# A change to a kernel

A Trainium2 kernel in Tile. Each change is traced through the code before it is run; then its result is given, and at the end why.

## The inputs

From the reference program:

~~~python
D_MODEL = 1024
BATCH = 1
SEQ = 1024
DEPTH = 1
D_MIX = D_MODEL
D_A = D_MIX // 2
D_B = D_MIX - D_A
HEAD_DIM = 64
N_GROUPS_A = D_A // HEAD_DIM
N_GROUPS_B = D_B // HEAD_DIM
K_SHORT = 3
K_CONFORMER = 31
K_FFN = 3
D_FF = 2816
D_IN = 3 * D_A + 2 * D_B
RMS_EPS = 1e-6
LN_EPS = 1e-5
kernel_name = "hybrid_shortconv_conformer_convffn_block"
_drawn_inputs = setup_inputs
def setup_inputs(seed: int = 0) -> dict:
    key = jax.random.key(seed)
    ks = jax.random.split(key, 16)
    f32 = jnp.float32
    def nrm(k, shape, scale):
        return jax.random.normal(k, shape, f32) * scale
    return {
        "x": jax.random.normal(ks[0], (BATCH, SEQ, D_MODEL), f32),
        "norm_mix_g": 1.0 + nrm(ks[1], (DEPTH, D_MODEL), 0.05),
        "w_in": nrm(ks[2], (DEPTH, D_MODEL, D_IN), D_MODEL ** -0.5),
        "conv_a_w": nrm(ks[3], (DEPTH, K_SHORT, D_A), K_SHORT ** -0.5),
        "conv_b_w": nrm(ks[4], (DEPTH, K_CONFORMER, D_B), K_CONFORMER ** -0.5),
        "conv_b_b": nrm(ks[5], (DEPTH, D_B), 0.02),
        "ln_b_g": 1.0 + nrm(ks[6], (DEPTH, D_B), 0.05),
        "ln_b_b": nrm(ks[7], (DEPTH, D_B), 0.02),
        "w_out": nrm(ks[8], (DEPTH, D_MIX, D_MODEL), D_MIX ** -0.5),
        "norm_ffn_g": 1.0 + nrm(ks[9], (DEPTH, D_MODEL), 0.05),
        "w_gate": nrm(ks[10], (DEPTH, D_MODEL, D_FF), D_MODEL ** -0.5),
        "w_up": nrm(ks[11], (DEPTH, D_MODEL, D_FF), D_MODEL ** -0.5),
        "conv_ffn_w": nrm(ks[12], (DEPTH, K_FFN, D_FF), K_FFN ** -0.5),
        "w_down": nrm(ks[13], (DEPTH, D_FF, D_MODEL), D_FF ** -0.5),
        "norm_final_g": 1.0 + nrm(ks[14], (D_MODEL,), 0.05),
    }
def setup_inputs(seed=0):
    import zlib
    import numpy as np
    out = dict(_drawn_inputs(seed))
    spreads = {}
    factors = {'conv_b_b': 4.19, 'ln_b_b': 7.642}
    for name, (base, spread) in spreads.items():
        noise = np.random.default_rng([zlib.crc32(name.encode()), seed]).standard_normal(out[name].shape)
        drawn = base * np.exp(spread * noise) if base else spread * noise
        out[name] = __import__('jax').numpy.asarray(drawn.astype(out[name].dtype))
    for name, factor in factors.items():
        out[name] = (out[name] * factor).astype(out[name].dtype)
    return out
~~~

## The kernel

This version passes the check below. Parts that the changes do not touch are left out, as marked.

~~~python
from contextlib import ExitStack
import concourse.bass as bass
import concourse.tile as tile
from concourse import mybir
from concourse._compat import with_exitstack
F32 = mybir.dt.float32
F32R = mybir.dt.float32r
AF = mybir.ActivationFunctionType
ALU = mybir.AluOpType
PSUM = bass.MemoryType.PSUM
P = 128
S = 1024
H = 512
D = 1024
KD = D // P
D_A = 512
NJ = D_A // P
NCT = 2560 // P
NF = 2816 // P
KC = 31
RMS_EPS = 1e-6
# ... lines 22 to 28 stand in the diff
WB, TB, NWU = 4, 5, 8
UW = S + 2 * UPAD
G_MIX, G_FFN, G_FIN = 0, 8, 16
W_A = 24
W_B = W_A + 3 * NJ
B_B = W_B + KC * NJ
LN_G = B_B + NJ
LN_B = LN_G + NJ
W_F = LN_B + NJ
NCONST = W_F + 3 * NF
@with_exitstack
def block_kernel(ctx: ExitStack, tc, xT, win01, win, wout, wgate, wup, wdown, consts, outT):
    nc = tc.nc
    def open_pool(name, bufs, side="left", **kw):
        return tc.alloc_tile_pool(name=name, bufs=bufs, side=side, reuse_waits="tile", **kw)
    cpool = open_pool("const", 1)
    apool = open_pool("arena", 1)
# ... lines 46 to 58 stand in the diff
    eps_r = cpool.tile([P, 1], F32, name="eps_r")
    eps_l = cpool.tile([P, 1], F32, name="eps_l")
    R = [apool.tile([P, 8, H], F32R, name=f"r{i}") for i in range(6)]
    u = ucp.tile([P, NJ * UW], F32, name="u")
    c = ucp.tile([P, NJ * S], F32, name="c")
    rr = rrp.tile([P, 2 * S], F32, name="rr")
    h1 = [(R[0], R[1]), (R[2], R[3])]
    yA = [R[4], R[5]]
    yB = [R[0], R[1]]
    xs = [c.rearrange("p (k t) -> p k t", t=H), u[:, : 8 * H].rearrange("p (k t) -> p k t", t=H)]
    ub = [u[:, i * UW : i * UW + S] for i in range(NJ)]
    cb = [c[:, i * S : i * S + S] for i in range(NJ)]
    xr = ub[:2] + cb + ub[2:]
    r1, rsq = rr[:, :S], rr[:, S:]
    r2 = r1
    def f32(ap):
        return ap.bitcast(F32)
    def pool(out, a, b, op):
        nc.gpsimd.tensor_tensor(out=out, in0=a, in1=b, op=op)
    def minus(eng, out, a, b):
        eng.tensor_tensor(out=out, in0=a, in1=b, op=ALU.subtract)
    def col(i):
        return cst[:, i : i + 1]
    def half(ap, h):
        return ap[h] if isinstance(ap, list) else ap[:, h * H : h * H + H]
    def scratch(name):
        return tmp.tile([P, S], F32, tag="t", name=name)
    def psum():
        return [ps.tile([P, H], F32, tag="mm", name="mm") for _ in range(2)]
    def urgent():
        return tc.high_priority(offset=3000)
    order = []
    for j in range(NJ):
        order += [("in", 16 + j), ("in", 12 + j)]
    for j in range(NJ):
        order += [("in", j), ("in", 8 + j), ("in", 4 + j)]
    N_IN = len(order)
    order += 2 * [("out", dt) for dt in range(KD)]
    N_OUT = len(order)
    def w_src(key):
        return (win if key[0] == "in" else wout)[key[1]]
    def hilo():
        return [wspl.tile([P, D], F32R, tag=t, name=t) for t in ("whi", "wlo")]
    def load_raw(p, tag, src, n=D):
        t = p.tile([P, n], F32, tag=tag, name=tag)
        nc.sync.dma_start(t, src)
        return t
    def split(y, hi, lo, lo_eng):
        nc.scalar.activation(hi, y, AF.Copy)
        minus(lo_eng, lo, y, f32(hi))
    prepped = {}
    def prep(idx):
        raw = load_raw(wraw, "raw", w_src(order[idx]))
        hi, lo = hilo()
        split(raw, hi, lo, nc.gpsimd if idx >= 6 else nc.vector)
        prepped[idx] = tuple(t.rearrange("p (k m) -> p k m", m=P) for t in (hi, lo))
    nprep = [0]
    def get(idx, ahead=2):
        while nprep[0] <= min(idx + ahead, len(order) - 1):
            prep(nprep[0])
            nprep[0] += 1
        return prepped[idx]
    def mm3(out, whi, wlo, hi, lo, first, last):
        nc.tensor.matmul(out, whi, hi, start=first, stop=False)
        nc.tensor.matmul(out, whi, lo, start=False, stop=False)
        nc.tensor.matmul(out, wlo, hi, start=False, stop=last)
    def mm_half(pt, w, acts, h):
        for k in range(KD):
            mm3(half(pt, h), w[0][:, k, :], w[1][:, k, :], *acts(h, k), k == 0, k == KD - 1)
    def mm_both(outs, ws, acts, hook=None):
        n = len(ws)
        for k, (wh, wl) in enumerate(ws):
            a = [acts(h, k) for h in range(2)]
            for w, z, s0, s1 in ((wh, 0, k == 0, False), (wh, 1, False, False), (wl, 0, False, k == n - 1)):
                for h in range(2):
                    nc.tensor.matmul(outs[h], w, a[h][z], start=s0, stop=s1)
            if hook:
                hook(k)
    def mm_tile(idx, acts, hook=None):
        whi, wlo = get(idx)
        pt = psum()
        mm_both(pt, [(whi[:, k, :], wlo[:, k, :]) for k in range(KD)], acts, hook)
        return pt
    def total_parts(a, eng):
        st = stp.tile([P, S], F32R, tag="st", name="st")
        hi, lo = st[:, :H], st[:, H:]
        nc.scalar.activation(hi, a, AF.Copy)
        minus(eng, lo, a, f32(hi))
        return hi, lo
    def total_of(hi, lo):
        m = psm.tile([P, H], F32, tag="sm", name="total")
# ... lines 150 to 152 left out
    def total(a, eng):
        return total_of(*total_parts(a, eng))
# ... lines 155 to 157 left out
    def a1(h, k):
# ... lines 159 to 163 left out
    nc.vector.memset(R[5][:, 0, :].bitcast(F32), 1.0)
    wu = psm.tile([P, H], F32, tag="sm", name="wu")
    for _ in range(NWU):
        nc.tensor.matmul(wu, ones_r, R[5][:, 0, :], start=True, stop=True)
    warm = cpool.tile([P, 1], F32, name="warm")
    nc.scalar.activation(warm, eps_r, AF.Sqrt)
    def load_h1(h, k):
        hi, lo = h1[h]
        x = xs[h][:, k, :]
        nc.scalar.activation(hi[:, k, :], x, AF.Copy, scale=col(G_MIX + k))
        nc.vector.scalar_tensor_tensor(lo[:, k, :], x, col(G_MIX + k), f32(hi[:, k, :]), ALU.mult, ALU.subtract)
    acc1 = [accp.tile([P, H], F32, tag=f"acc{h}", name=f"acc1{h}") for h in range(2)]
    def sq_h1(h, k):
# ... lines 177 to 179 left out
        else:
            sq = scratch("sq")
            nc.scalar.activation(sq[:, :H], x, AF.Square)
            eng = nc.gpsimd if h == 0 or k < 3 else nc.vector
            eng.tensor_tensor(out=acc1[h], in0=acc1[h], in1=sq[:, :H], op=ALU.add)
    def stat_h1(h):
        r = half(r1, h)
        std = scratch("std")[:, :H]
        rstd(total(acc1[h], nc.vector), std, r, eps_r, D)
        pool(half(rsq, h), r, r, ALU.mult)
    w01 = []
    for i in range(2):
        w01.append([wspl.tile([P, D], F32R, tag=t, name=f"{t}{i}").rearrange("p (k m) -> p k m", m=P) for t in ("whi", "wlo")])
    nprep[0] = 2
    raw01 = rr.rearrange("p (k i m) -> p k i m", i=2, m=P)
    def load_w01(a, b):
        nc.scalar.dma_start(raw01[:, a:b], win01[:, a:b])
    def split_w01(a, b):
        for i, (hi, lo) in enumerate(w01):
# ... lines 199 to 213 left out
    with tc.manual_schedule(engines={nc.tensor.engine}):
        for h in range(2):
            for k in range(KD):
# ... lines 217 to 221 left out
                for wz, xz in ((0, 0), (0, 1), (1, 0)):
                    for pt, w in zip((pg, pv), w01):
                        nc.tensor.matmul(pt[h], w[wz][:, k, :], a1(h, k)[xz], start=k + wz + xz == 0, stop=k == KD - 1 and wz == 1)
                sq_h1(h, k)
                if h == 1 and k == 3:
                    with urgent():
                        stat_h1(0)
        def late_stat(k):
            if k == 5:
                with urgent():
                    stat_h1(1)
        pg1 = mm_tile(2, a1, late_stat)
    def uj(j, a, n):
        return u[:, j * UW + a : j * UW + a + n]
    def b_tile(j, pg, pv):
        t = scratch(f"g{j}")
        with urgent():
            for h in range(2):
                g, r = half(t, h), half(r1, h)
# ... lines 241 to 244 left out
    for j in range(NJ):
        nc.gpsimd.memset(uj(j, 0, UPAD), 0.0)
        nc.gpsimd.memset(uj(j, UPAD + S, UPAD), 0.0)
    def conv_b(j, h, dve=True):
        fin = half(cb[j], h)
        acc = psm.tile([P, H], F32, tag="sm", name="cv") if dve else fin
        for k in range(KC):
            src = uj(j, UPAD + h * H + k - KC // 2, H)
            w = col(W_B + j * KC + k)
            if k == 0:
                nc.scalar.activation(acc, src, AF.Identity, scale=w, bias=col(B_B + j))
            elif not dve:
                t = accp.tile([P, H], F32, tag=f"acc{k % 2}", name="tap")
                nc.scalar.activation(t, src, AF.Copy, scale=w)
                pool(acc, acc, t, ALU.add)
            else:
                nc.vector.scalar_tensor_tensor(fin if k == KC - 1 else acc, src, w, acc, ALU.mult, ALU.add)
# ... lines 262 to 266 left out
                if next(g, 0) == 0:
                    gens.remove(g)
    def late():
        return tc.high_priority(offset=-LATE)
    LATE = 1200
    for j in range(NJ):
        if j:
            pg = pg1 if j == 1 else mm_tile(2 * j, a1)
            pv = mm_tile(2 * j + 1, a1)
        b_tile(j, pg, pv)
        with late():
            if j == 0:
                run(conv_b(0, 0), conv_b(0, 1))
            if j == 2:
                run(conv_b(1, 0), conv_b(2, 0))
            if j == 3:
                run(conv_b(3, 0), conv_b(2, 1))
                run(conv_b(3, 1))
            if j == 1:
                run(conv_b(1, 1, False))
    for j in range(NJ):
        base = 2 * NJ + 3 * j
        ph = mm_tile(base, a1)
        m = scratch(f"m{j}")
        y = scratch(f"y{j}")
        with urgent():
            for h in range(2):
                nc.scalar.activation(half(m, h), ph[h], AF.Copy)
        pc = mm_tile(base + 1, a1)
        with urgent():
            for h in range(2):
                nc.vector.tensor_tensor(out=half(m, h), in0=pc[h], in1=half(m, h), op=ALU.mult)
            pool(m, m, rsq, ALU.mult)
            nc.scalar.activation(y, m, AF.Copy, scale=col(W_A + 3 * j + 1))
            nc.vector.scalar_tensor_tensor(y[:, 1:], m[:, : S - 1], col(W_A + 3 * j), y[:, 1:], ALU.mult, ALU.add)
            nc.vector.scalar_tensor_tensor(y[:, : S - 1], m[:, 1:], col(W_A + 3 * j + 2), y[:, : S - 1], ALU.mult, ALU.add)
            pool(y, y, r1, ALU.mult)
        pb = mm_tile(base + 2, a1)
        with urgent():
            for h in range(2):
                nc.vector.tensor_tensor(out=half(y, h), in0=pb[h], in1=half(y, h), op=ALU.mult)
                split(half(y, h), yA[h][:, j, :], yA[h][:, NJ + j, :], nc.gpsimd)
    def layernorm(h):
        cc = [half(cb[j], h) for j in range(NJ)]
        s, std = half(ub[2 * h], 0), half(ub[2 * h], 1)
        q, r = half(ub[2 * h + 1], 0), half(ub[2 * h + 1], 1)
        nc.vector.tensor_tensor(out=s, in0=cc[0], in1=cc[1], op=ALU.add)
        nc.vector.tensor_tensor(out=s, in0=s, in1=cc[2], op=ALU.add)
        nc.vector.tensor_tensor(out=s, in0=s, in1=cc[3], op=ALU.add)
        m = total(s, nc.vector)
        for j in range(NJ):
            nc.vector.scalar_tensor_tensor(cc[j], m, -1.0 / D_A, cc[j], ALU.mult, ALU.add)
            nc.scalar.activation(q if j == 0 else s, cc[j], AF.Square)
            if j:
                nc.vector.tensor_tensor(out=q, in0=q, in1=s, op=ALU.add)
        rstd(total(q, nc.vector), std, r, eps_l, D_A)
        for j in range(NJ):
            nc.vector.tensor_tensor(out=cc[j], in0=cc[j], in1=r, op=ALU.mult)
            nc.scalar.activation(cc[j], cc[j], AF.Silu, scale=col(LN_G + j), bias=col(LN_B + j))
            split(cc[j], yB[h][:, j, :], yB[h][:, NJ + j, :], nc.vector)
    def y_of(h, k):
        t, j = (yA, k) if k < NJ else (yB, k - NJ)
        return t[h][:, j, :], t[h][:, NJ + j, :]
    def out_mm(pt, e, w, h, ks):
        for k in ks:
            mm3(half(pt, e), w[0][:, k, :], w[1][:, k, :], *y_of(h, k), k == 0, k == KD - 1)
    x2d = dpool.tile([KD, P, S], F32, name="x2d")
    yd = {o: dpool.tile([P, NCH * PPC, H], F32, name=f"yd{o}") for o in OPS}
    ytail = dpool.tile([NTAIL, P, S], F32, name="ytail")
    def out_done(pt, dt, h, acc):
        x = half(xr[dt], h)
        with urgent():
            nc.vector.tensor_tensor(out=x, in0=half(pt, dt % 2), in1=x, op=ALU.add)
        nc.sync.dma_start(x2d[dt, :, h * H : h * H + H], x)
        if dt == 0:
            nc.scalar.activation(acc, x, AF.Square)
        else:
            sq = scratch("sq")
            nc.scalar.activation(sq[:, :H], x, AF.Square)
            if h == 0:
# ... lines 347 to 353 stand in the diff
        for d in ds:
            nc.vector.scalar_tensor_tensor(blk(d, h), blk(d, h), col(G_FFN + d), half(r2, h), ALU.mult, ALU.mult)
    def to_op(o, d0, h):
        for i in range(4):
            split(blk(d0 + i, h), xop[o][:, i, :], xop[o][:, 4 + i, :], nc.vector)
    def diff(d0, d1, dst, eng):
        for i in range(4):
            (da, ha), (db, hb), (dd, hd) = d0, d1, dst
            eng.tensor_tensor(out=blk(dd + i, hd), in0=blk(da + i, ha), in1=blk(db + i, hb), op=ALU.subtract)
    def stat_r2(h, acc):
        std = scratch("std")[:, :H]
        rstd(total(acc, nc.vector), std, half(r2, h), eps_r, D)
    HEAD = 4
    accs2 = [accp.tile([P, H], F32, tag=f"acc{h}", name=f"acc2{h}") for h in range(2)]
    for h in range(2):
        pts, ws = {}, {}
        def start(dt):
            ws[dt] = get(N_IN + 8 * h + dt, 0 if h == 0 and dt < HEAD else 2)
            if dt % 2 == 0:
                pts[dt // 2] = psum()
        head = HEAD if h == 0 else 0
        for dt in range(head):
            start(dt)
            out_mm(pts[dt // 2], dt % 2, ws[dt], h, range(NJ - 1))
        if h == 0:
            with urgent():
                layernorm(0)
            layernorm(1)
        for dt in range(KD):
            nc.sync.dma_start(half(xr[dt], h), xT[h, :, dt])
            if dt >= head:
                start(dt)
            out_mm(pts[dt // 2], dt % 2, ws[dt], h, range(NJ - 1 if dt < head else 0, KD))
            out_done(pts[dt // 2], dt, h, accs2[h])
            if h == 1 and dt == 1:
                stat_r2(0, accs2[0])
                norm_x(0, range(KD))
                to_op("B11", 0, 0)
                to_op("B21", 4, 0)
    def g_job(f):
        raw = load_raw(wraw, "raw", wgate[f])
        hl = hilo()
# ... lines 396 to 458 stand in the diff
                x = self.x(o, k)
                for wz, xz in ((0, 0), (0, 1), (1, 0)):
# ... lines 461 to 508 stand in the diff
    def ff_done(f, g, v):
        cc = tt()
        w = W_F + 3 * f
        nc.scalar.activation(cc, g, AF.Copy, scale=col(w + 1))
        nc.vector.scalar_tensor_tensor(cc[:, 1:], g[:, : S - 1], col(w), cc[:, 1:], ALU.mult, ALU.add)
        nc.vector.scalar_tensor_tensor(cc[:, : S - 1], g[:, 1:], col(w + 2), cc[:, : S - 1], ALU.mult, ALU.add)
        nc.scalar.activation(cc, cc, AF.Silu)
        nc.vector.tensor_tensor(out=cc, in0=v, in1=cc, op=ALU.mult)
        if f >= NF - NTAIL:
            nc.sync.dma_start(ytail[f - (NF - NTAIL)], cc)
            return
        ys[f] = cc
        if f % 2 == 0:
            return
        ye, yo, t12, t34 = ys.pop(f - 1), ys.pop(f), tt(), tt()
        pool(half(t12, 0), half(ye, 1), half(ye, 0), ALU.subtract)
        pool(half(t12, 1), half(yo, 1), half(t12, 0), ALU.subtract)
        pool(half(t34, 0), half(yo, 1), half(ye, 1), ALU.subtract)
# ... lines 527 to 587 stand in the diff
        for e in range(2):
            nc.sync.dma_start(
# ... lines 590 to 658 stand in the diff
            tw[d] = parts(sl, 0, NTAIL)
# ... lines 660 to 672 stand in the diff
    def scale(d, h):
        x = half(xf[d], h)
        nc.scalar.activation(x, x, AF.Copy, scale=col(G_FIN + d))
    def done(b, d, h):
        x = half(xf[d], h)
        nc.vector.tensor_tensor(out=x, in0=b, in1=x, op=ALU.add)
        sq = scr("sq")[:, :H] if d else accs[h]
        nc.scalar.activation(sq, x, AF.Square)
        if d:
            nc.vector.tensor_tensor(out=accs[h], in0=accs[h], in1=sq, op=ALU.add)
    def fin(d, h, a, b, eng):
        x = xf[d][:, h * H + a : h * H + b]
        eng.tensor_tensor(out=x, in0=x, in1=rf[:, h * H + a : h * H + b], op=ALU.mult)
# ... lines 686 to 697 stand in the diff
            b = bank("y")
            tail_mm(b, d, 1)
            if d == 1:
                m0 = total3(*hp)
            done(b, d, 1)
            scale(d, 1)
            if d == 0:
                hp = total3_parts(accs[0])
            if d == 1:
                std = scr("std")[:, :H]
                nc.scalar.activation(std, m0, AF.Sqrt, bias=eps_r, scale=1.0 / D)
            if d == 2:
                nc.vector.reciprocal(rf[:, :H], std)
                for dd in range(KD):
                    fin(dd, 0, 0, H, nc.gpsimd)
                    if dd % 2:
                        store(dd // 2, 0, 0, H)
        last = bank("y")
        tail_mm(last, KD - 1, 1)
        x = half(xf[KD - 1], 1)
        sq, std = scr("sq")[:, :H], scr("std")[:, :H]
        ms = []
        for a, b in PIECES:
            nc.vector.tensor_tensor(out=x[:, a:b], in0=last[:, a:b], in1=x[:, a:b], op=ALU.add)
            nc.vector.tensor_tensor(out=sq[:, a:b], in0=x[:, a:b], in1=x[:, a:b], op=ALU.mult)
            m = bank("total")
            nc.tensor.matmul(m[:, a:b], ones, accs[1][:, a:b], start=True, stop=False)
            nc.tensor.matmul(m[:, a:b], ones, sq[:, a:b], start=False, stop=True)
            ms.append(m)
        for (a, b), m in zip(PIECES, ms):
            nc.scalar.activation(std[:, a:b], m[:, a:b], AF.Sqrt, bias=eps_r, scale=1.0 / D)
            if a == 0:
                scale(KD - 1, 1)
            nc.vector.reciprocal(rf[:, H + a : H + b], std[:, a:b])
            for d0, eng in ((0, nc.vector), (4, nc.gpsimd)):
                for d in range(d0, d0 + 4):
# ... lines 734 to 740 stand in the diff
    import concourse.bacc as bacc
    from concourse.bass_utils import run_bass_kernel_spmd
    a = {k: np.asarray(v) for k, v in inputs.items()}
    def cols(w, n):
        return w.reshape(KD, P, n, P).transpose(2, 1, 0, 3).reshape(n, P, D)
    def per(v, n):
        return v.reshape(n, P).T
    def taps(w, n):
        return w.reshape(-1, n, P).transpose(2, 1, 0).reshape(P, -1)
    win = cols(a["w_in"][0], NCT)
    arrays = {
        "xT": a["x"][0].T.reshape(KD, P, 2, H).transpose(2, 1, 0, 3),
        "win01": win[[16, 12]].reshape(2, P, KD, P).transpose(1, 2, 0, 3),
        "win": win,
        "wout": cols(a["w_out"][0], KD),
        "wgate": cols(a["w_gate"][0], NF),
        "wup": cols(a["w_up"][0], NF),
        "wdown": a["w_down"][0].reshape(NF, P, KD, P).transpose(2, 1, 0, 3),
        "consts": np.concatenate(
            [
                per(a["norm_mix_g"][0], KD),
                per(a["norm_ffn_g"][0], KD),
                per(a["norm_final_g"], KD),
                taps(a["conv_a_w"][0], NJ),
                taps(a["conv_b_w"][0], NJ),
                per(a["conv_b_b"][0], NJ),
                per(a["ln_b_g"][0], NJ),
                per(a["ln_b_b"][0], NJ),
                taps(a["conv_ffn_w"][0], NF),
            ],
            axis=1,
        ),
    }
    arrays = {k: np.ascontiguousarray(v) for k, v in arrays.items()}
    nc = bacc.Bacc("TRN2", target_bir_lowering=False, num_devices=1)
    args = [nc.dram_tensor(k, v.shape, F32, kind="ExternalInput").ap() for k, v in arrays.items()]
    out = nc.dram_tensor("outT", (KD, P, S), F32, kind="ExternalOutput").ap()
    with tile.TileContext(nc, schedule_with_timeline_sim=True) as tc:
        block_kernel(tc, *args, out)
    r = run_bass_kernel_spmd(nc, [arrays], core_ids=[0])
    y = r.results[0]["outT"].reshape(D, S).T
    return np.ascontiguousarray(y)[None]
~~~

## The check

Each version is built for the chip and then run in the instruction-level simulator with its race detector on. The run must end, and the outputs must be finite and agree with the reference within bounds. A version can fail by a data race, a semaphore race, a deadlock, NaN or inf, wrong values, a read of memory that it has not written, or a refusal by the build. The simulator fills memory that was never written with NaN and refuses most reads of bytes that still belong to an earlier tile. Tile gives a tile its slot at its first write; tiles of one tag take their slots in the order in which the code first writes them, while other ready work may be reordered; a deadlock over slots is found when the kernel is built. The race detector takes semaphore waits and drains, with what follows from them, as order. Queue order serves between TensorE's matmuls and transposes, except in the row-tile case below; on another engine it does not order a compute instruction's write after an earlier compute instruction's read, whatever the distance. It also counts as data races, when nothing orders them, two engines on one PSUM bank and 32-partition quadrant, reads included; two matmuls from different row tiles of one tiling mode into one bank and quadrant; and two Pool instructions in which different Q7 cores both read or both write the same 16 partitions, the cores being counted from each operand's start partition. A wait on an engine's compute instruction covers its earlier compute instructions. Most reads of SBUF or PSUM bytes last written under another tensor's name are refused, padding included.

## Change 1, to the kernel above

~~~diff
--- before.py
+++ after.py
@@ -22,7 +22,7 @@
 LN_EPS = 1e-5
 NCH, PPC = 3, 3
 NTAIL = NF - 2 * NCH * PPC
-NHEAD = 3
+NHEAD = 4
 UPAD = 16
 PIECES = [(0, 192), (192, 384), (384, 512)]
 OPS = ("B11", "B21", "T1", "T2", "T4", "T3", "B22")
@@ -46,13 +46,13 @@
     wraw = open_pool("wraw", 2)
     wspl = open_pool("wspl", WB)
     dpool = tc.alloc_tile_pool(name="dram", bufs=1, space=bass.MemoryType.DRAM)
+    ps = open_pool("ps", 6, space=PSUM)
+    psm = open_pool("psm", 2, space=PSUM)
     ucp = open_pool("uc", 1, side="right")
+    rrp = open_pool("rr", 1, side="right")
     tmp = open_pool("tmp", TB)
     accp = open_pool("accp", 1)
     stp = open_pool("stp", 1)
-    rrp = open_pool("rr", 1)
-    ps = open_pool("ps", 6, space=PSUM)
-    psm = open_pool("psm", 2, space=PSUM)
     cst = cpool.tile([P, NCONST], F32, name="cst")
     ones = cpool.tile([P, P], F32, name="ones")
     ones_r = cpool.tile([P, P], F32R, name="ones_r")
@@ -347,7 +347,7 @@
                 pool(acc, acc, sq[:, :H], ALU.add)
             else:
                 nc.vector.tensor_tensor(out=acc, in0=acc, in1=sq[:, :H], op=ALU.add)
-    xop = {"B11": R[2], "B21": R[3], "T1": R[0], "T2": R[4], "T4": R[1], "T3": R[5]}
+    xop = {"B11": R[2], "B21": R[3], "T1": R[0], "T4": R[4], "T3": R[1], "B22": R[5]}
     def blk(d, h):
         return half(xr[d], h)
     def norm_x(h, ds):
@@ -396,63 +396,45 @@
         split(raw, *hl, nc.vector)
         return raw, hl
     gj = {f: g_job(f) for f in range(NHEAD)}
-    with urgent():
-        stat_r2(1, accs2[1])
-        norm_x(1, range(4))
-        diff((0, 1), (0, 0), (0, 0), nc.vector)
-        to_op("T1", 0, 0)
-        norm_x(1, range(4, KD))
-    for p in (psm, ps, rrp, stp, accp, tmp):
-        p.release()
-    pf = open_pool("pf", 8, space=PSUM)
-    xo6 = open_pool("xo6", 1)
-    wsum = open_pool("wsum", 2)
-    rup = open_pool("rup", 1)
-    cpy = open_pool("cpy", 2)
-    xop["B22"] = xo6.tile([P, 8, H], F32R, name="xb22")
-    with urgent():
-        diff((4, 1), (0, 0), (0, 0), nc.vector)
-        to_op("T2", 0, 0)
-        diff((0, 0), (4, 0), (4, 0), nc.gpsimd)
-        diff((4, 1), (0, 1), (0, 1), nc.gpsimd)
-        to_op("T4", 4, 0)
-        to_op("T3", 0, 1)
-        to_op("B22", 4, 1)
-    ucp.release()
-    tp = open_pool("t", 6, side="right")
-    a22p = open_pool("a22", 2, side="right")
     def parts(hl, a, n):
         return [t[:, a : a + n * P].rearrange("p (k m) -> p k m", m=P) for t in hl]
     def g_parts(hl, n):
         return {"A11": parts(hl, 0, n), "A12": parts(hl, n * P, n)}
-    def s_job(n, g, v, sums, apool22):
-        w = n * P
-        s12 = sums.tile([P, 2 * w], F32, tag="s", name="s12")
-        s34 = sums.tile([P, 2 * w], F32, tag="s", name="s34")
-        pool(s12[:, :w], v[:, :w], v[:, w : 2 * w], ALU.add)
-        pool(s12[:, w:], s12[:, :w], g[:, :w], ALU.subtract)
-        pool(s34[:, :w], g[:, :w], v[:, :w], ALU.subtract)
-        pool(s34[:, w:], g[:, w : 2 * w], s12[:, w:], ALU.subtract)
-        h12 = [t[:, : 2 * w] for t in hilo()]
-        split(s12, *h12, nc.vector)
-        h22 = [apool22.tile([P, w], F32R, tag=t, name=t) for t in ("ahi", "alo")]
-        split(v[:, w : 2 * w], *h22, nc.vector)
-        h34 = [t[:, : 2 * w] for t in hilo()]
-        split(s34, *h34, nc.vector)
-        return {
-            "S1": parts(h12, 0, n), "S2": parts(h12, w, n), "S3": parts(h34, 0, n), "S4": parts(h34, w, n),
-            "A22": parts(h22, 0, n),
-        }
+    class Sums:
+        def __init__(self, n, eng=None):
+            self.n, self.w, self.eng = n, n * P, eng or nc.gpsimd
+        def sum_of(self, a, b, op):
+            t = wsum.tile([P, H], F32, tag="s", name="s")[:, : self.w]
+            self.eng.tensor_tensor(out=t, in0=a, in1=b, op=op)
+            return t
+        def first(self, g, v):
+            w, h12 = self.w, hilo()
+            s1 = self.sum_of(v[:, :w], v[:, w : 2 * w], ALU.add)
+            self.s2 = self.sum_of(s1, g[:, :w], ALU.subtract)
+            for i, s in enumerate((s1, self.s2)):
+                split(s, *[t[:, i * w : i * w + w] for t in h12], nc.vector)
+            return {"S1": parts(h12, 0, self.n), "S2": parts(h12, w, self.n)}
+        def second(self, g, v, pool22=None):
+            w = self.w
+            h22 = [pool22.tile([P, H], F32R, tag=t, name=t) for t in ("ahi", "alo")] if pool22 else hilo()
+            split(v[:, w : 2 * w], *[t[:, :w] for t in h22], nc.vector)
+            h34 = hilo()
+            s4 = self.sum_of(g[:, w : 2 * w], self.s2, ALU.subtract)
+            s3 = self.sum_of(g[:, :w], v[:, :w], ALU.subtract)
+            for i, s in enumerate((s3, s4)):
+                split(s, *[t[:, i * w : i * w + w] for t in h34], nc.vector)
+            return {"A22": parts(h22, 0, self.n), "S3": parts(h34, 0, self.n), "S4": parts(h34, w, self.n)}
     def bank(name):
-        return pf.tile([P, H], F32, tag="b", name=name)
-    def copy_of(b, name, p):
-        t = p.tile([P, H], F32, tag="c", name=name)
+        return ps.tile([P, H], F32, tag="mm", name=name)
+    def bank2(name):
+        return psm.tile([P, H], F32, tag="sm", name=name)
+    def copy_of(b, name):
+        t = cpy.tile([P, H], F32, tag="c", name=name)
         nc.scalar.activation(t, b, AF.Copy)
         return t
     class Pair:
-        def __init__(self, n, x, emit, done, cp):
-            self.n, self.x, self.emit, self.done, self.cp = n, x, emit, done, cp
-            self.w = {}
+        def __init__(self, n, x):
+            self.n, self.x, self.w = n, x, {}
         def mul(self, out, s, o, first=True):
             w, n = self.w[s], self.n
             for k in range(n):
@@ -461,48 +443,40 @@
                     nc.tensor.matmul(
                         out, w[wz][:, k, :], x[xz], start=first and k + wz + xz == 0,
                         stop=k == n - 1 and wz == 1, skip_group_check=not first)
-        def m1(self):
+        def m1(self, copy=True):
             self.a = bank("a")
             self.mul(self.a, "A11", "B11")
+            if copy:
+                with urgent():
+                    self.after1()
+        def m2(self):
+            self.b = bank2("b")
+            self.mul(self.b, "A12", "B21")
             with urgent():
-                self.a0 = copy_of(self.a, "a0", self.cp)
-        def m2(self):
-            b = bank("b")
-            self.mul(b, "A12", "B21")
-            with urgent():
-                self.emit(0, 0, self.a0, b, ALU.add)
+                self.after2()
         def m5(self):
             self.c = bank("c")
             self.mul(self.c, "S1", "T1")
-        def rest(self):
+            with urgent():
+                self.after5()
+        def m6(self):
             self.mul(self.a, "S2", "T2", False)
             with urgent():
-                self.a1 = copy_of(self.a, "a1", self.cp)
-            d = bank("d")
-            self.mul(d, "A22", "T4")
+                self.after6()
+        def m4(self):
+            self.d = bank2("d")
+            self.mul(self.d, "A22", "T4")
+            with urgent():
+                self.after4()
+        def m7(self):
             self.mul(self.a, "S3", "T3", False)
             with urgent():
-                a2 = copy_of(self.a, "a2", self.cp)
-                self.emit(1, 1, a2, self.c, ALU.add)
-                self.emit(1, 0, a2, d, ALU.subtract)
+                self.after7()
         def m3(self):
             self.mul(self.c, "S4", "B22", False)
             with urgent():
-                self.emit(0, 1, self.a1, self.c, ALU.add)
+                self.after3()
             self.done()
-    pending = []
-    def flush():
-        if pending:
-            pending.pop().m3()
-    def step(p, begun=False):
-        if not begun:
-            p.m1()
-        flush()
-        if not begun:
-            p.m2()
-            p.m5()
-        p.rest()
-        pending.append(p)
     ys = {}
     def tt():
         return tp.tile([P, S], F32, tag="t", name="t")
@@ -527,61 +501,148 @@
         pool(half(t34, 1), half(t12, 1), half(yo, 0), ALU.subtract)
         for o, t, h in (("B11", ye, 0), ("B21", yo, 0), ("T1", t12, 0), ("T2", t12, 1), ("T3", t34, 0), ("T4", t34, 1), ("B22", yo, 1)):
             nc.sync.dma_start(yd[o][:, f // 2, :], half(t, h))
-    def ff_pair(f):
-        gv = {}
-        def emit(m, h, a, b, op):
-            if m not in gv:
-                gv[m] = tt()
-            nc.vector.tensor_tensor(out=half(gv[m], h), in0=a, in1=b, op=op)
-        p = Pair(4, lambda o, k: (xop[o][:, k, :], xop[o][:, 4 + k, :]), emit, lambda: ff_done(f, gv[0], gv[1]), cpy)
-        return p
-    def ff_sums(f, raw=None):
-        if raw is None:
-            raw = load_raw(wraw, "raw", wgate[f])
-        return s_job(4, raw, load_raw(rup, "up", wup[f]), wsum, a22p)
-    fp = [ff_pair(f) for f in range(NF)]
+    class Ffn(Pair):
+        def __init__(self, f):
+            super().__init__(4, lambda o, k: (xop[o][:, k, :], xop[o][:, 4 + k, :]))
+            self.f, self.g, self.v, self.held = f, None, None, f < NHEAD
+        def add(self, out, a, b, op=ALU.add):
+            nc.vector.tensor_tensor(out=out, in0=a, in1=b, op=op)
+        def after1(self):
+            self.a0 = copy_of(self.a, "a0")
+        def after2(self):
+            if self.held:
+                self.add(self.a0, self.a0, self.b)
+            else:
+                self.g = tt()
+                self.add(half(self.g, 0), self.a0, self.b)
+        def after5(self):
+            pass
+        def after6(self):
+            self.a1 = copy_of(self.a, "a1")
+        def after4(self):
+            pass
+        def after7(self):
+            a2 = copy_of(self.a, "a2")
+            self.v = tt()
+            self.add(half(self.v, 1), a2, self.c)
+            self.add(half(self.v, 0), a2, self.d, ALU.subtract)
+            if self.held:
+                self.g = tt()
+                nc.scalar.activation(half(self.g, 0), self.a0, AF.Copy)
+        def after3(self):
+            self.add(half(self.g, 1), self.a1, self.c)
+        def done(self):
+            ff_done(self.f, self.g, self.v)
+    fp = [Ffn(f) for f in range(NF)]
     for f in range(NHEAD):
         fp[f].w.update(g_parts(gj[f][1], 4))
+    def raw_g(f):
+        return load_raw(wraw, "raw", wgate[f])
+    def raw_u(f):
+        return load_raw(rup, "up", wup[f])
+    def ff_sums(f, raw):
+        up, s = raw_u(f), Sums(4)
+        fp[f].w.update(s.first(raw, up))
+        fp[f].w.update(s.second(raw, up, a22p))
     def ff_prep(f):
         raw, hl = g_job(f)
         fp[f].w.update(g_parts(hl, 4))
-        fp[f].w.update(ff_sums(f, raw))
-    for f in range(NHEAD):
-        fp[f].m1()
-        fp[f].m2()
-    for f in range(2):
-        fp[f].w.update(ff_sums(f))
-        fp[f].m5()
+        ff_sums(f, raw)
+    V = nc.vector
+    both = {nc.tensor.engine, V.engine}
+    with tc.manual_schedule(engines=both):
+        fp[0].m1(copy=False)
+        with urgent():
+            stat_r2(1, accs2[1])
+            norm_x(1, range(4))
+            diff((0, 1), (0, 0), (0, 0), V)
+            to_op("T1", 0, 0)
+    for p in (stp, accp, tmp):
+        p.release()
+    wsum = open_pool("wsum", 3)
+    rup = open_pool("rup", 1)
+    cpy = open_pool("cpy", 5)
+    with tc.manual_schedule(engines=both):
+        with urgent():
+            fp[0].after1()
+        fp[0].m2()
+        fp[1].m1()
+        fp[1].m2()
+        sums = [Sums(4, V), Sums(4, V)]
+        rg = [raw_g(0), raw_g(1)]
+        for f in range(2):
+            fp[f].w.update(sums[f].first(rg[f], raw_u(f)))
+        with urgent():
+            norm_x(1, range(4, KD))
+            diff((4, 1), (0, 0), (0, 0), V)
+    rrp.release()
+    xo6 = open_pool("xo6", 1)
+    xop["T2"] = xo6.tile([P, 8, H], F32R, name="xt2")
+    with tc.manual_schedule(engines=both):
+        with urgent():
+            to_op("T2", 0, 0)
+        for f in range(2, NHEAD):
+            fp[f].m1()
+            fp[f].m2()
+        for f in range(2):
+            fp[f].m5()
+        fp[0].w.update(sums[0].second(rg[0], raw_u(0)))
+        with urgent():
+            diff((0, 0), (4, 0), (4, 0), V)
+            to_op("T4", 4, 0)
+            diff((4, 1), (0, 1), (0, 1), V)
+            to_op("T3", 0, 1)
+        fp[0].m6()
+        fp[0].m4()
+        fp[1].w.update(sums[1].second(rg[1], raw_u(1)))
+        with urgent():
+            to_op("B22", 4, 1)
+    ucp.release()
+    a22p = open_pool("a22", 2, side="right")
+    tp = open_pool("t", 6, side="right")
     with tc.manual_schedule(engines={nc.tensor.engine}):
-        for f in range(NF):
-            if f == 1:
-                fp[2].w.update(ff_sums(2))
-            if f + 1 < NF and f + 1 >= NHEAD:
-                ff_prep(f + 1)
-            if f == 2:
-                flush()
-                fp[f].m5()
-            step(fp[f], f < NHEAD)
-        flush()
-    for p in (a22p, tp, cpy, rup, wsum, xo6):
-        p.release()
+        ff_sums(2, raw_g(2))
+        fp[0].m7()
+        fp[1].m6()
+        fp[1].m4()
+        fp[0].m3()
+        fp[1].m7()
+        for f in range(2, NF):
+            p = fp[f]
+            if f + 1 < NF:
+                if f + 1 < NHEAD:
+                    ff_sums(f + 1, raw_g(f + 1))
+                else:
+                    ff_prep(f + 1)
+            if f < NHEAD:
+                p.m5()
+                fp[f - 1].m3()
+            else:
+                p.m1()
+                fp[f - 1].m3()
+                p.m2()
+                p.m5()
+            p.m6()
+            p.m4()
+            p.m7()
+        fp[-1].m3()
+    xo6.release()
+    tp.release()
     xrp = open_pool("xr", 1, side="right")
     xd = [xrp.tile([P, 2, S], F32, name=f"xd{i}") for i in range(4)]
-    dsum = open_pool("dsum", 2)
-    d22 = open_pool("d22", 2)
-    dcp = open_pool("dcp", 3)
-    ysp = open_pool("ys", 2)
-    drp = open_pool("drp", 1)
+    ysp = open_pool("ys", 4)
     W3 = PPC * P
     rblocks = [R[i][:, j, :] for i in (2, 3, 0, 4, 1, 5) for j in range(8)]
     def xblock(o, k, z):
         return rblocks[OPS.index(o) * 2 * PPC + z * PPC + k]
+    def stage(src):
+        t = ysp.tile([P, H], F32, tag="ys", name="ys")
+        nc.sync.dma_start(t, src)
+        return t
     def load_ops(ch, ops):
         for o in ops:
-            t = ysp.tile([P, PPC, H], F32, tag="ys", name="ys")
-            nc.sync.dma_start(t, yd[o][:, ch * PPC : ch * PPC + PPC, :])
             for k in range(PPC):
-                split(t[:, k, :], xblock(o, k, 0), xblock(o, k, 1), nc.vector)
+                split(stage(yd[o][:, ch * PPC + k, :]), xblock(o, k, 0), xblock(o, k, 1), nc.vector)
     def load_d(p, tag, d, ch):
         t = p.tile([P, 2 * W3], F32, tag=tag, name=tag)
         f0 = 2 * PPC * ch
@@ -590,69 +651,85 @@
                 t[:, e * W3 : e * W3 + W3].rearrange("p (f m) -> p f m", m=P),
                 wdown[d, :, f0 : f0 + 2 * PPC].rearrange("p (f e) m -> p e f m", e=2)[:, e])
         return t
-    def down_prep(ch, dp):
-        raw = load_d(wraw, "raw", 2 * dp, ch)
-        hl = [t[:, : 2 * W3] for t in hilo()]
-        split(raw, *hl, nc.vector)
-        w = g_parts(hl, PPC)
-        w.update(s_job(PPC, raw, load_d(drp, "dr", 2 * dp + 1, ch), dsum, d22))
-        return w
-    def down_pair(dp, w):
-        def emit(m, h, a, b, op):
-            x = half(xd[dp][:, m, :], h)
-            pool(x, x, a, ALU.add)
-            nc.vector.tensor_tensor(out=x, in0=x, in1=b, op=op)
-        p = Pair(PPC, lambda o, k: (xblock(o, k, 0), xblock(o, k, 1)), emit, lambda: None, dcp)
-        p.w = w
-        return p
-    steps = [(ch, dp) for ch in range(NCH) for dp in range(4)]
+    class Down(Pair):
+        def __init__(self, ch, dp):
+            super().__init__(PPC, lambda o, k: (xblock(o, k, 0), xblock(o, k, 1)))
+            self.ch, self.dp = ch, dp
+        def prep1(self):
+            self.raw = load_d(wraw, "raw", 2 * self.dp, self.ch)
+            hl = [t[:, : 2 * W3] for t in hilo()]
+            split(self.raw, *hl, nc.vector)
+            self.w.update(g_parts(hl, PPC))
+        def prep2(self):
+            v, s = load_d(rup, "up", 2 * self.dp + 1, self.ch), Sums(PPC)
+            self.w.update(s.first(self.raw, v))
+            self.w.update(s.second(self.raw, v, a22p))
+        def out(self, m, h):
+            return half(xd[self.dp][:, m, :], h)
+        def add(self, m, h, b, op=ALU.add):
+            nc.vector.tensor_tensor(out=self.out(m, h), in0=self.out(m, h), in1=b, op=op)
+        def add_copy(self, m, h, t):
+            pool(self.out(m, h), self.out(m, h), t, ALU.add)
+        def after1(self):
+            self.add_copy(0, 0, copy_of(self.a, "a0"))
+        def after2(self):
+            self.add(0, 0, self.b)
+        def after5(self):
+            self.add(1, 1, self.c)
+        def after6(self):
+            self.add(0, 1, self.a)
+        def after4(self):
+            self.add(1, 0, self.d, ALU.subtract)
+        def after7(self):
+            a2 = copy_of(self.a, "a2")
+            self.add_copy(1, 1, a2)
+            self.add_copy(1, 0, a2)
+        def after3(self):
+            self.add(0, 1, self.c)
+        def done(self):
+            pass
+    couples = [[Down(ch, 2 * i + e) for e in range(2)] for ch in range(NCH) for i in range(2)]
+    def down_prep(i):
+        for p in couples[i]:
+            p.prep1()
+        for p in couples[i]:
+            p.prep2()
     with tc.manual_schedule(engines={nc.tensor.engine}):
         load_ops(0, OPS)
-        dw = {steps[0]: down_prep(*steps[0])}
-        for i, (ch, dp) in enumerate(steps):
+        down_prep(0)
+        for i, pair in enumerate(couples):
+            ch = pair[0].ch
             if ch == 0:
-                for e in range(2):
-                    nc.sync.dma_start(xd[dp][:, e, :], x2d[2 * dp + e])
-            if i + 1 < len(steps):
-                dw[steps[i + 1]] = down_prep(*steps[i + 1])
-            p = down_pair(dp, dw[ch, dp])
-            p.m1()
-            flush()
-            if dp == 0 and ch:
+                for p in pair:
+                    for e in range(2):
+                        nc.sync.dma_start(xd[p.dp][:, e, :], x2d[2 * p.dp + e])
+            for p in pair:
+                p.m1()
+            if i:
+                for p in couples[i - 1]:
+                    p.m3()
+            if ch and i % 2 == 0:
                 load_ops(ch, OPS[-1:])
-            p.m2()
-            p.m5()
-            p.rest()
-            pending.append(p)
-            if dp == 3 and ch + 1 < NCH:
+            if i + 1 < len(couples):
+                down_prep(i + 1)
+            for step in ("m2", "m5", "m6", "m4", "m7"):
+                for p in pair:
+                    getattr(p, step)()
+            if i % 2 and ch + 1 < NCH:
                 load_ops(ch + 1, OPS[:-1])
-        flush()
-    for p in (drp, ysp, dcp, d22, dsum):
-        p.release()
-    tq = open_pool("tq", 4)
-    acc3 = open_pool("acc3", 1)
-    st3 = open_pool("st3", 1)
-    yst = open_pool("yst", 2)
-    xf = [xd[d // 2][:, d % 2, :] for d in range(KD)]
-    rf = acc3.tile([P, S], F32, name="rf")
     free = rblocks[42:] + rblocks[:10]
     def yblock(h, i, z):
         return free[h * 8 + 2 * i + z]
-    for h in range(2):
+    def load_tail(h):
         for i in range(NTAIL):
-            t = yst.tile([P, H], F32, tag="y", name="y")
-            nc.sync.dma_start(t, ytail[i, :, h * H : h * H + H])
-            split(t, yblock(h, i, 0), yblock(h, i, 1), nc.vector)
-    def scr(name):
-        return tq.tile([P, S], F32, tag="t", name=name)
+            split(stage(ytail[i, :, h * H : h * H + H]), yblock(h, i, 0), yblock(h, i, 1), nc.vector)
     tw = {}
     def tail_prep(dp):
+        hl = hilo()
         for e in range(2):
             d = 2 * dp + e
             raw = wraw.tile([P, NTAIL * P], F32, tag="raw", name="rawt")
             nc.sync.dma_start(raw.rearrange("p (f m) -> p f m", m=P), wdown[d, :, NF - NTAIL :])
-            if e == 0:
-                hl = hilo()
             a = e * NTAIL * P
             sl = [t[:, a : a + NTAIL * P] for t in hl]
             split(raw, *sl, nc.vector)
@@ -660,13 +737,32 @@
     def tail_mm(b, d, h):
         for i in range(NTAIL):
             mm3(b, tw[d][0][:, i, :], tw[d][1][:, i, :], yblock(h, i, 0), yblock(h, i, 1), i == 0, i == NTAIL - 1)
+    load_tail(0)
+    tail_prep(0)
+    b0 = []
+    with tc.manual_schedule(engines={nc.tensor.engine}):
+        for d in range(2):
+            b0.append(bank("y"))
+            tail_mm(b0[d], d, 0)
+        for p in couples[-1]:
+            p.m3()
+    load_tail(1)
+    for p in (ysp, cpy, rup, wsum):
+        p.release()
+    tq = open_pool("tq", 4)
+    acc3 = open_pool("acc3", 1)
+    st3 = open_pool("st3", 1)
+    xf = [xd[d // 2][:, d % 2, :] for d in range(KD)]
+    rf = acc3.tile([P, S], F32, name="rf")
+    def scr(name):
+        return tq.tile([P, S], F32, tag="t", name=name)
     accs = [acc3.tile([P, H], F32, name=f"acc3{h}") for h in range(2)]
     def total3_parts(a):
         st = st3.tile([P, S], F32R, tag="st", name="st")
         split(a, st[:, :H], st[:, H:], nc.vector)
         return st[:, :H], st[:, H:]
     def total3(hi, lo):
-        m = bank("total")
+        m = bank2("total")
         nc.tensor.matmul(m, ones_r, hi, start=True, stop=False)
         nc.tensor.matmul(m, ones_r, lo, start=False, stop=True)
         return m
@@ -686,12 +782,14 @@
     def store(dp, h, a, b):
         src = xd[dp][:, :, h * H + a : h * H + b]
         nc.sync.dma_start(outT[2 * dp : 2 * dp + 2, :, h * H + a : h * H + b].rearrange("k p t -> p k t"), src)
-    for dp in range(4):
-        tail_prep(dp)
-        for d in (2 * dp, 2 * dp + 1):
-            b = bank("y")
-            tail_mm(b, d, 0)
-            done(b, d, 0)
+    with tc.manual_schedule(engines={nc.tensor.engine}):
+        for d in range(KD):
+            if d >= 2:
+                if d % 2 == 0:
+                    tail_prep(d // 2)
+                b0.append(bank("y"))
+                tail_mm(b0[d], d, 0)
+            done(b0[d], d, 0)
             scale(d, 0)
     with tc.manual_schedule(engines={e.engine for e in (nc.tensor, nc.vector, nc.scalar, nc.gpsimd)}):
         for d in range(KD - 1):
@@ -734,7 +832,7 @@
                     fin(d, 1, a, b, eng)
                 for dp in (d0 // 2, d0 // 2 + 1):
                     store(dp, 1, a, b)
-    for p in (yst, st3, acc3, tq, xrp, pf, dpool, wspl, wraw, apool, cpool):
+    for p in (st3, acc3, tq, xrp, a22p, psm, ps, dpool, wspl, wraw, apool, cpool):
         p.release()
 def kernel(**inputs):
     import numpy as np
~~~

### Trace

1. Hunks in order.
 - `NHEAD` 3 to 4.
 - `ps` and `psm` open early and stay to the end; `rrp` moves to the right side.
 - `xop`: T2 goes to a new `xo6` tile, B22 to R[5], T4 to R[4], T3 to R[1].
 - `Sums` replaces `s_job`; it uses `wsum` (3 slots), `hilo()` (tags whi/wlo, 4 slots) and optionally `a22p`.
 - `Pair` is split into m1..m7 with `after*` hooks, on banks "mm" (6) and "sm" (2).
 - `Ffn` holds `a0` for the first NHEAD pairs in `cpy` (tag "c", 5 slots); `tp` tag "t" keeps 6.
 - The head is reordered under `manual_schedule`, with pool releases between.
 - `Down` works in couples; `ysp` becomes [P, H] with 4 slots; the tail overlaps the last couple's m3; the final release list follows.

2. Space, in bytes per partition.
 - Base: const 960+512+512+3·32 = 2080, arena 98304, wraw 8192, wspl 32768, giving 141344.
 - Early: uc 33280, tmp 20480, accp 4096, stp 4096, rr 8192 give 211488, only moved about.
 - Head: base + 33280 + wsum 6144 + rup 4096 + cpy 10240 + xo6 16384 = 211488.
 - FFN: base + 20480 + 16384 + tp 24576 + a22 8192 = 210976.
 - Down: base + 20480 + 8192 + xr 32768 + ys 8192 = 210976.
 - Tail: base + 8192 + 32768 + tq 16384 + acc3 8192 + st3 4096 = 210976.
 - The Trainium skill's page on SBUF puts the usable space at about 208 KiB, 212992 bytes. All fit.
 - Releases are last-in first-out on each side: `rrp` before `ucp`, `xo6` before `ysp` opens, `tp` before `xrp` opens.

3. Operand algebra. T1 = (0,1)-(0,0) goes into (0,0); T2 = (4,1)-(0,0) overwrites it after `to_op("T1", 0, 0)`; T4 = (0,0)-(4,0) follows `to_op("T2", 0, 0)`; T3 = (4,1)-(0,1); B22 is (4,1), untouched. B21 was taken by `to_op("B21", 4, 0)` before (4,0) is overwritten. The values agree with the removed lines.

4. PSUM. In the head, `a` of pairs 0..3 takes 4 "mm" banks and `c` of pairs 0 and 1 takes 2, six in all. Pair 2's `c` comes after `fp[0].m7()` in TensorE order, which frees `a` of pair 0 once `after7` has run. For couples: 2 `c` held plus 2 new `a`, the old `a` having been freed by m7, which fits. `b` and `d` pass through the 2 "sm" banks, with each reader right behind. Accumulating on after a copy (`first=False`) keeps the bits that m1 set: the PSUM page says that ScalarE and VectorE accesses do not clear them and permits a synchronised read in the middle of a group. The counts close, provided `after7` can run.

5. The whi/wlo slots, 4. g0..g3 fill them. h12(0) follows fp[0].m2, h12(1) follows fp[1].m2, and A22(0) and h34(0) follow m2 of pairs 2 and 3. A22(1) takes the slot that `fp[0].m6()` frees, and h34(1) the one that `fp[0].m4()` frees. h12(2) follows fp[1].m6 or m4. h34(3) needs fp[1].m3, which in TensorE order stands after fp[2].m5 and so needs only h12(2). No cycle here.

6. `wsum`, 3 slots: s1(0)=A, s2(0)=B, s1(1)=C, s2(1)=A once s1(0) has been split, s4(0)=C, s3(0)=B after s4(0) has read s2(0). It closes. `wraw` holds rg[0] and rg[1] until `second`; raw_g(2) takes rg[0]'s slot. `rup` gets four separate loads, each freed after its reads.

7. `cpy`, 5 slots, tag "c": can the copies of the four heads fill it? The code's first writes run:
 - `after1` of fp[0], `self.a0 = copy_of(self.a, "a0")`: slot 1.
 - `after1` of fp[1], fp[2], fp[3]: slots 2, 3, 4, all before any m6, because `for f in range(2, NHEAD)` precedes `fp[0].m6()`.
 - `after6` of fp[0], `self.a1 = copy_of(self.a, "a1")`: slot 5.
 - `after7` of fp[0], `a2 = copy_of(self.a, "a2")`: a sixth tile.

8. Which of the five can be freed before a2(0) is written? With `held` true for f < 4, `after2` only does `self.add(self.a0, self.a0, self.b)` in place, so each a0 lives until its own `after7`: `nc.scalar.activation(half(self.g, 0), self.a0, AF.Copy)`. a1(0) lives until `self.add(half(self.g, 1), self.a1, self.c)` in `after3`.
 - a0(1) needs fp[1].after7, whose own a2(1) comes later in tag "c" than a2(0). Its g(1) also follows v(0) and g(0) in tag "t".
 - a0(2) and a0(3) are later still.

9. Could a0(0)'s reader be moved ahead of a2(0)? ScalarE is not under manual order in that last block (`engines={nc.tensor.engine}`), so as plain work it could. But it is the first write of g(0), a `tt()` tile with tag "t". The code writes v first: `self.v = tt()` and `self.add(half(self.v, 1), a2, self.c)`, then `self.g = tt()`. Tiles of one tag get their first write in code order, so g(0) waits for v(0), and v(0)'s first write reads a2(0). The chain is: a2(0) needs a slot; the slot needs a0(0) or a1(0) read; both readers write g(0); g(0) waits for v(0); v(0) reads a2(0). That is a cycle.

10. Does a spare `tp` slot break it? `tp` has 6 free slots, but the order of first writes rather than the count holds g(0). Does a1(0)'s reader come first another way? `after3` writes half of the same g(0), and follows fp[0].m7 and m3. No exit. With three heads, a0 ×3 + a1 + a2 would make exactly 5; here 4 + 1 + 1 = 6 against `open_pool("cpy", 5)`.

11. Remaining places. `Down`: copies a0 and a2 go straight into `pool` adds on already loaded `xd` tiles, so `cpy` drains freely. `after5` reads `c` before m3 adds to it, as required. The tail's `yblock(0, ...)` uses rblocks 42..47, 0 and 1, whereas the last m3 reads B22 at 36..41: no overlap. All `pool` operands are in SBUF.

12. Weighing. Nothing before the head FFN pairs fails in the printed lines. The cycle over the `cpy` slots depends on neither timing nor data, since the four a0 tiles and a1(0) precede a2(0) in tag order on every schedule. The build should find that a2(0) can never get a slot. Forecast: deadlock at build.

Verdict before the run: it deadlocks (chance of passing: 5 in 100).

### Result

The version deadlocked.

~~~text
DeadlockException: Deadlock detected!
Tile a2_2904 (needed by I-2905, InstActivation from kernel.py::433) is waiting for a slot of tag 'c' of pool 'cpy' (bufs=5); all of that tag's slots are held by a0_2582, a0_2611, a0_2692, a0_2721, a1_2815.
Tile up_3101 (needed by I-3102, InstDMACopy from kernel.py::104) is waiting for a slot of tag 'up' (without tag= or offset=, a tile's tag is its name) of pool 'rup' (bufs=1); all of that tag's slots are held by up_2978.
Tile raw_3205 (needed by I-3206, InstDMACopy from kernel.py::104) is waiting for a slot of tag 'raw' (without tag= or offset=, a tile's tag is its name) of pool 'wraw' (bufs=2); all of that tag's slots are held by raw_2976, raw_3095.
Tile whi_2980 (needed by I-2986, InstActivation from kernel.py::107) is waiting for a slot of tag 'whi' (without tag= or offset=, a tile's tag is its name) of pool 'wspl' (bufs=4); all of that tag's slots are held by whi_2769, whi_2836, whi_2868, whi_2882.
Tile s_2998 (needed by I-2999, InstTensorTensor from kernel.py::408) is waiting for a slot of tag 's' (without tag= or offset=, a tile's tag is its name) of pool 'wsum' (bufs=3); all of that tag's slots are held by s_2982, s_2984, s_2996.
If the tiles on a line above must be live at the same time, raise bufs= for their tag or give some of them another tag.
  line 876, in kernel: with tile.TileContext(nc, schedule_with_timeline_sim=True) as tc:
~~~

## Trying a fix

Steps 7 to 10 found this: a2_2904 is pair 0's a2; a0_2582, a0_2611, a0_2692 and a0_2721 are the four held a0, a1_2815 is a1(0). The `up`, `raw`, `whi` and `s` lines follow. Writing g before a2 in `after7` lets a0(0) go; a sixth slot exceeds about 208 KiB.

~~~diff
--- before.py
+++ after.py
@@ -523,11 +523,11 @@
             pass
         def after7(self):
+            if self.held:
+                self.g = tt()
+                nc.scalar.activation(half(self.g, 0), self.a0, AF.Copy)
             a2 = copy_of(self.a, "a2")
             self.v = tt()
             self.add(half(self.v, 1), a2, self.c)
             self.add(half(self.v, 0), a2, self.d, ALU.subtract)
-            if self.held:
-                self.g = tt()
-                nc.scalar.activation(half(self.g, 0), self.a0, AF.Copy)
         def after3(self):
             self.add(half(self.g, 1), self.a1, self.c)
~~~

g(0) now reads a0(0) first, so a2(0) gets its slot. After v(0), a1(1) takes the slot of a2(0): a0 of pairs 1 to 3, a1(0) and a1(1) make five, and `after3` in `fp[0].m3()`, before `fp[1].m7()`, frees a1(0) for a2(1). Tag "t" peaks at six, with ye, yo, t12, t34, g and v. No space is added. The remaining risk is a fault in `Down` or the tail that the deadlock hid. Chance of passing: 77 in 100.

The patched version passed the check.

The run confirms that the reordered lines clear the deadlock and that no second fault in `Down` or the tail was hidden behind it; the patched version was not run on a chip. The patch removes the cycle itself, and keeps the change whole. In each held pair it gives up writing v before g.

## Why change 1 failed

The deciding rule is the check's statement that tiles of one tag are first written in code order. It holds g behind v in tag "t", however many slots `tp` has free, while v's first write reads the a2 that has no slot. Before the change, `emit(0, 0, self.a0, b, ALU.add)` in `m2` used up each a0 at once and wrote g before v, so two `cpy` slots were enough.

On a chip. The build stops while the instructions are being ordered, so no program exists and nothing reaches a chip.

The trace in hindsight. Steps 7 to 9 decided it: the count of tag "c", and the order of first writes in tag "t" that takes away ScalarE's freedom to reorder. The result bears out step 10 as well: the six slots of `tp` give no exit. Recounted, step 2's sums stand at 211488 and 210976 bytes, and with `wspl`, `wsum`, `rup` and `wraw` unchanged the patched version passed, as steps 5 and 6 led one to expect. Step 4's "each reader right behind" is loose for `d` of an `Ffn` pair: `after4` is `pass`, and `d` is read only in `after7`, behind a2.

To carry over. When a change keeps more copies live across a head phase, count that tag's live tiles at the next first write against `bufs`, and check whether the reader that would free one writes a tile that must come, in its own tag's order, after a tile whose first write needs the missing slot.
